# A change to a kernel

A Trainium2 kernel in raw Bass. Each change is traced through the code before it is run; then its result is given, and at the end why.

## The inputs

From the reference program:

~~~python
D_MODEL = 1024
BATCH = 1
SEQ = 256
DEPTH = 1
HEAD_DIM = 64
ROT_DIM = HEAD_DIM // 4
ROPE_THETA = 500000.0
NORM_EPS = 1e-6
NEG_INF = -1e30
BIG = 1e30
A_HEADS = 8
A_BLOCK = 256
A_TOPK = 3
A_QBLOCK = 64
B_HEADS = 8
B_KV_HEADS = 2
B_GROUP = B_HEADS // B_KV_HEADS
CMP_LEN = 32
CMP_STRIDE = 16
CMP_HIDDEN = 256
SLC_BLOCK = 64
SLC_TOPN = 16
WINDOW = 512
B_QBLOCK = 64
PEER_HEADS = 8
PEER_NKEYS = 128
PEER_N = PEER_NKEYS * PEER_NKEYS
PEER_QDIM = 256
PEER_HALF = PEER_QDIM // 2
PEER_TOPK = 16
PEER_CHUNK = 128
A_WIDTH = A_HEADS * HEAD_DIM
B_WIDTH = B_HEADS * HEAD_DIM
B_KV_WIDTH = B_KV_HEADS * HEAD_DIM
N_BRANCH = 2
IN_COLS = 3 * A_WIDTH + B_WIDTH + 6 * B_KV_WIDTH + 3 * B_HEADS + N_BRANCH * D_MODEL
DEPTH_2 = 2
N_MIXERS = 2
N_ATTN_LAYERS = (DEPTH_2 + 1) // 2
N_POOL_LAYERS = DEPTH_2 // 2
GRID_W = 64
EPS = 1e-6
N_HEADS = D_MODEL // HEAD_DIM
N_KV_HEADS = 4
GQA_GROUP = N_HEADS // N_KV_HEADS
Q_BLOCK = 128
ROPE_THETA_2 = 10000.0
ROPE_PAIRS = HEAD_DIM // 4
def setup_inputs(seed=0):
    out = dict(first_inputs(seed))
    for name, value in second_inputs(seed + 1).items():
        if name != "x":
            out[name + "_2"] = value
    return out
def setup_inputs(seed=0):
    import zlib
    import numpy as np
    out = dict(_drawn_inputs(seed))
    spreads = {}
    factors = {'b_merge': 2.994,
     'a_q_g': 4.592,
     'a_k_g': 3.921,
     'b_q_g': 3.898,
     'b_kc_g': 6.066,
     'b_ks_g': 5.519,
     'b_kw_g': 5.397,
     'cmp_pos_k': 4.72,
     'cmp_k_b1': 8.0,
     'cmp_k_b2': 8.0,
     'cmp_v_b1': 5.614,
     'cmp_v_b2': 3.386,
     'attn_norm_2': 4.946,
     'attn_q_gain_2': 8.0,
     'attn_k_gain_2': 7.574,
     'xattn_norm_2': 7.773,
     'mem_norm_2': 5.405,
     'ffn_conv_b_2': 3.004}
    for name, (base, spread) in spreads.items():
        noise = np.random.default_rng([zlib.crc32(name.encode()), seed]).standard_normal(out[name].shape)
        drawn = base * np.exp(spread * noise) if base else spread * noise
        out[name] = __import__('jax').numpy.asarray(drawn.astype(out[name].dtype))
    for name, factor in factors.items():
        out[name] = (out[name] * factor).astype(out[name].dtype)
    return out
~~~

## The kernel

This version passes the check below. Parts that the changes do not touch are left out, as marked.

~~~python
from contextlib import ExitStack
import numpy as np
import concourse.bass as bass
from concourse import mybir
F32 = mybir.dt.float32
F32R = mybir.dt.float32r
U32 = mybir.dt.uint32
BF16 = mybir.dt.bfloat16
ALU = mybir.AluOpType
ACT = mybir.ActivationFunctionType
AXX = mybir.AxisListType.X
P = 128
S = 256
T = S // P
D = 1024
KD = D // P
HD = 64
NEG = -1e30
LOW = -3.0e38
EPS = 1e-6
A_HEADS = B_HEADS = 8
KV_HEADS = 2
N_NORMED = 28
NORMED = N_NORMED * HD
AV, VS, VW, KC, VC, BG = NORMED, NORMED + 512, NORMED + 640, NORMED + 768, NORMED + 896, NORMED + 1024
PROJ = BG + 3 * B_HEADS
N_WIN = -(-PROJ // 512)
CMP_LEN, CMP_STRIDE, CMP_HID = 32, 16, 256
N_CMP = (S - CMP_LEN) // CMP_STRIDE + 1
PEER_HEADS, NKEYS, TOPK = 8, 128, 16
DEPTH2 = 2
N_HEADS, N_KV = 16, 4
# ... lines 33 to 39 left out
RAW = 8
# ... lines 41 to 100 left out
    return who, sum(1 for _, w in GROUPS[:q + 1] if w == who)
NORMS = ["norm1", "mem", "norm2", "attn", "x0", "ffn0", "pool", "x1", "ffn1", "final"]
TURNS = ["norm1", "norm2", "mem0", "mem1", "attn", "x0", "ffn0", "x1", "ffn1"]
GAINS_OF = TURNS + ["pool"]
WIDE = ["out", "xv0", "peer", "xv1", "wo", "xo0", "ffd0", "xo1", "ffd1"]
JOBS = {"ab": 0, "self": 24, "x0": 40, "x1": 44}
class Columns:
    def __init__(self, at=0):
        self.at = at
# ... lines 110 to 113 left out
IDENT, EPSC, GAINS, IOTA = SM.take(P), SM.take(1), SM.take(len(GAINS_OF) * KD), SM.take(NKEYS)
# ... lines 115 to 119 left out
MASK, CMASK, CANY, CPOS = L1.take(T * S), L1.take(T * N_CMP), L1.take(T), L1.take(2 * 16)
CB1, CB2, CW2, KCG = L1.take(2 * CMP_HID), L1.take(2 * HD), L1.take(2 * 2 * HD), L1.take(HD)
def block_stack(nc: bass.Bass, x, mem, weights, expert_u, expert_v, small, layer1, band, wide_gains, out):
    with ExitStack() as ctx:
        def sb(name, shape, dt=F32):
            return ctx.enter_context(nc.sbuf_tensor(name, shape, dt))
        def sem(name):
            return ctx.enter_context(nc.semaphore(name))
        smalls = sb("smalls", [P, SM.at])
        stat = sb("stat", [P, 8])
        att = sb("att", [P, 3, 4, T])
# ... lines 131 to 144 left out
        PS = [ctx.enter_context(nc.psum_tensor(f"bank{b}", [P, 512], F32)) for b in range(8)]
        ident = smalls[:, IDENT]
# ... lines 147 to 153 left out
        def tensor(scope, name, *dims, dt=F32):
            return scope.enter_context(nc.sbuf_tensor(name, [P, *dims], dt))
        def area(t, cols, *dims, dt=None):
            v = t[:, cols.take(int(np.prod(dims)))]
            if dt is not None:
                v = v.bitcast(dt)
            names = " ".join(f"d{i}" for i in range(len(dims)))
            sizes = {f"d{i}": d for i, d in enumerate(dims)}
            return v.rearrange(f"p ({names}) -> p {names}", **sizes) if len(dims) > 1 else v
        def f32(ap):
            return ap.bitcast(F32)
        first = ExitStack()
        raw1a = tensor(first, "raw1a", 4, UNIT_COLS)
        X1 = tensor(first, "X1", T, D)
        layer = ExitStack()
        mgate = tensor(layer, "mgate", KD, 2, S)
        H1 = mgate[:, 0:4, :, :].rearrange("p k b s -> p (k b s)").rearrange("p (t d) -> p t d", t=T)
        projv = tensor(layer, "projv", T, PROJ - NORMED)
        yT = tensor(layer, "yT", 2, 2, 4, S, dt=F32R)
        inner = ExitStack()
# ... lines 174 to 184 stand in the diff
        rtmp1 = area(attn1, c, 4, T, N_NORMED, 8)
        c.at = 20 * S
        blocks = area(attn1, c, 2, 16, 2, N_CMP)
        c.at = 20 * S + 2048
        consts1 = area(attn1, c, L1.at)
        gate3 = area(attn1, c, T, 3 * B_HEADS)
        hstat1 = area(attn1, c, 3, T, N_NORMED)
        hid = area(attn1, c, 2, CMP_HID)
        hidT = area(attn1, c, 2, 2, 2 * N_CMP)
        kvc = area(attn1, c, 2, KV_HEADS, HD)
# ... lines 195 to 206 left out
        mask = consts1[:, MASK].rearrange("p (t n) -> p t n", t=T)
# ... lines 208 to 267 left out
        kxT = kv_in[:, 0, :].rearrange("p (k s) -> p k s", k=KD)
# ... lines 269 to 273 left out
        oT = tensor(inner, "oT", 2, KD, S, dt=F32R)
# ... lines 275 to 291 left out
        def head_block(n, end, src, sq, st):
            width = min(512, end - 512 * n)
# ... lines 294 to 299 left out
        park = nc.dram_tensor("parked", (7, P, 2048), F32).ap()
        def sb_raw(u):
            slot = u % RAW
# ... lines 303 to 305 left out
        in_x, in_x2 = [sem(f"in_x{t}") for t in range(T)], sem("in_x_again")
        in_small, in_more, in_layer1 = sem("in_small"), sem("in_more"), sem("in_layer1")
        in_mem, in_band, in_wide, in_kv = sem("in_mem"), sem("in_band"), sem("in_wide"), sem("in_kv")
        w_landed = [sem(f"w_landed{s}") for s in range(RAW)]
        w_hi, w_freed = sem("w_hi_made"), sem("w_freed")
        w_lo_alone, ropeg_made = sem("w_lo_odd_by_vector"), sem("rope_gains_made")
        w_lo_even, w_lo_odd, w_lo_choice = sem("w_lo_by_vector"), sem("w_lo_by_pool"), sem("w_lo_even_by_pool")
        u_landed = [sem(f"u_landed{s}") for s in range(2)]
        v_landed = [sem(f"v_landed{s}") for s in range(2)]
        u_hi, u_lo, v_hi, v_lo = sem("u_hi_made"), sem("u_lo_made"), sem("v_hi_made"), sem("v_lo_made")
        x_parked, k_parked, v_parked = sem("x_parked"), sem("k_parked"), [sem(f"v_parked{t}") for t in range(T)]
        m_parked, in_memT = sem("memT_parked"), sem("in_memT")
        first_v_landed = [sem(f"first_v_landed{n}") for n in range(4)]
        hT_made, hT_moved = sem("hT_made"), sem("hT_moved")
        early_landed = [sem(f"early_landed{n}") for n in range(BEFORE + 2)]
        bank_full = sem("bank_full")
        bank_freed = {"a": sem("bank_freed_by_scalar"), "d": sem("bank_freed_by_vector")}
        norm_sq, norm_root, norm_h, norm_t = sem("norm_sq"), sem("norm_root"), sem("norm_h"), sem("norm_t")
# ... lines 324 to 330 stand in the diff
        s_full, s_max, s_exp, s_prob = sem("scores_full"), sem("scores_max"), sem("scores_exp"), sem("scores_prob")
        t_full, t_out, y_full = sem("probsT_full"), sem("probsT_out"), sem("y_full")
        gate_less, gate_exp, ex_done = sem("gate_less"), sem("gate_exp"), sem("experts_done")
        hot_by_d, hot_by_p, hot_by_a = sem("hot_by_vector"), sem("hot_by_pool"), sem("hot_by_scalar")
        ones_made = sem("ones_made")
        hot_full, hot_out = sem("hot_full"), sem("hot_out")
        a_full, a_gelu, a_mul, a_hi = sem("a_full"), sem("a_gelu"), sem("a_times_gates"), sem("a_hi_made")
        a_w, a_v = sem("a_weighted"), sem("a_times_v")
        conv_a, conv_d, conv_s, conv_m = sem("conv_mid"), sem("conv_sum"), sem("conv_silu"), sem("conv_mul")
        pool_hi, pool_lo = sem("pool_hi"), sem("pool_lo")
        pool_done, final_h = sem("pool_done"), sem("final_h")
        chain = sem("vector_chain")
        stored = [sem(f"stored{n}") for n in range(2 * T)]
        def bank(name):
            return PS[4 + GROUP[name] % RING]
        def wait_full(eng, name):
            eng.wait_ge(bank_full, sum(1 for n, _ in GROUPS[:GROUP[name] + 1] if n[0] not in ("ya", "yb", "y2", "pt2", "yx")))
        def wait_freed(eng, name):
            who, count = freed(GROUP[name])
            if who == "t":
                eng.wait_ge(t_out, JOBS["self"] + 2 * (name[1] + 1))
            else:
                eng.wait_ge(bank_freed[who], count)
# ... lines 354 to 381 left out
        def units_to(name):
            kind, at = name[0], name[1:]
            last = {
# ... lines 385 to 391 left out
        def units_of_turn(name):
            first = {"norm1": ("win", 0, 0), "norm2": ("wq", 0), "attn": ("xk", 1, 6), "x": ("xq",), "ffn": ("ffu",)}
            key = first.get(name) or first.get(name[:-1])
            return UNIT[key if name in first else key + (int(name[-1]), 0)] + 3 if key else 0
        def split_word(name):
            return (name[:-1], int(name[-1])) if name[-1].isdigit() else (name,)
        def tok(t):
            return slice(t * P, (t + 1) * P)
        def heads_v(at, h):
# ... lines 401 to 421 stand in the diff
                    kv = 2 * (p // 4) + i
                    vat = (N_HEADS + N_KV + kv) * HD
                    yield dict(
# ... lines 425 to 438 stand in the diff
        def turned_blocks(use):
            if use == "ab":
                return [(0, 0, 0), (0, 1, P), (1, 1, 2 * P)]
            return [(kt, t, kt * S + t * P) for kt in range(T) for t in range(T)]
        def value_products(use, job):
            if job["y"][0] == "yb":
                return [(1, 2 * P, P, P, False, False), (0, 0, S, 0, False, True)]
# ... lines 446 to 451 stand in the diff
            "ab": (list(a_jobs()) + list(b_jobs()), SMx, Pr, PT),
            "self": (list(self_jobs()), None, Pr2, PT2), "x0": (list(cross_jobs(0)), None, Pr2, PT2),
            "x1": (list(cross_jobs(1)), None, Pr2, PT2),
# ... lines 455 to 468 left out
        def _(sp):
# ... lines 470 to 487 left out
            def load_early(e):
                at, n, _ = early_raw(e)
# ... lines 490 to 577 left out
        def _(pe):
            state = {"frees": 0}
            def mm(out, lhsT, rhs, start, stop, **kw):
                ins = pe.matmul(out, lhsT, rhs, start=start, stop=stop, **kw)
                if state["frees"]:
                    ins.then_inc(w_freed, 1)
                    state["frees"] = 0
                return ins
# ... lines 586 to 596 left out
            def open_bank(name):
                q = GROUP[name]
                if q >= RING:
                    wait_freed(pe, GROUPS[q - RING][0])
                return PS[4 + q % RING]
# ... lines 602 to 626 left out
            def token_major(kind, blocks, src, fresh, last_width=512):
                for n in range(blocks):
                    banks = [open_bank((kind, n, t)) for t in range(T)]
                    width = last_width if n == blocks - 1 else 512
# ... lines 631 to 639 left out
            def wide(name, unit, src, kt, ready):
                if WIDE.index(name):
                    wait_wide(pe, WIDE[WIDE.index(name) - 1])
                def products(k, w, t):
# ... lines 644 to 656 left out
                last = weights_of(*unit, kt - 1)
                frees, state["frees"] = state["frees"], 0
                products(kt - 1, last, 0).then_inc(wide_done, 1)
                products(kt - 2, w, 1)
                state["frees"] = frees
                products(kt - 1, last, 1).then_inc(wide_done, 1)
            def turn_compressed():
                pe.wait_ge(cmp_prob, 1)
                for m in range(4):
                    b = open_bank(("pct", m))
                    for s in range(2):
                        for t in range(T):
                            ins = pe.transpose(b[0:N_CMP, s * S + t * P:s * S + (t + 1) * P],
                                               scmp[:, (2 * m + s) * T + t, 0:N_CMP], ident)
                    ins.then_inc(bank_full, 1)
            def attention(use):
                jobs, _, Pb, Tb = USES[use]
                j0, n = JOBS[use], len(jobs)
                for step in range(n + 3):
                    if step < n:
                        job, j = jobs[step], j0 + step
                        if step >= 2:
                            pe.wait_ge(s_exp, j - 1)
# ... lines 680 to 687 stand in the diff
                        pe.wait_ge(s_prob, j + 1)
                        if step >= 4:
                            pe.wait_ge(t_out, j - 1)
                        for kt, t, at in turned_blocks(use):
                            ins = pe.transpose(PS[2 + j % 2][:, at:at + P], Pb[:, j % 3, t, kt * P:(kt + 1) * P], ident)
# ... lines 693 to 726 stand in the diff
                        for i in range(2):
                            j = j0 + 2 * (step - 1) + i
                            pe.wait_ge(s_prob, j + 1)
# ... lines 730 to 746 stand in the diff
            token_major("win", N_WIN, HT, "norm1", PROJ - 512 * (N_WIN - 1))
            for kv, at in enumerate((KC, VC)):
                b = open_bank(("win2", kv))
                wait_freed(pe, ("win", N_WIN - 1, 0))
                wait_freed(pe, ("win", N_WIN - 1, 1))
                for g in range(KV_HEADS):
# ... lines 753 to 768 left out
                    w = tiles_of(weights_of("cmp", kv, q), k=4)
# ... lines 770 to 807 left out
            wait_freed(pe, ("qkt", 3))
            wait_freed(pe, ("kcT",))
            for h in range(B_HEADS):
                g, r = h // 4, h % 4
                if r == 0:
                    b = open_bank(("scmp", g))
                for t in range(T):
                    ins = mm(b[:, (2 * r + t) * 16:(2 * r + t) * 16 + N_CMP], qkT[HD * g:HD * g + HD, 4 + r, tok(t)],
                             kcT[HD * g:HD * g + HD, 0:N_CMP], True, True)
# ... lines 817 to 824 stand in the diff
                w = tiles_of(weights_of("up", f), k=8)
                for br in range(2):
                    for k in range(4):
                        ins = mm3(b[:, br * S:(br + 1) * S], lambda a: w(a)[:, 4 * br + k, :],
                                  lambda c: yT[:, c, br, k, :], k == 0, k == 3)
# ... lines 830 to 863 left out
            for m in range(3):
                b = open_bank(("et", m))
                for t in range(T):
                    src = ex[:, m, t, :] if m < 2 else tvk[:, t, :, :].rearrange("p k h -> p (k h)")
# ... lines 868 to 982 left out
        def _(pool):
# ... lines 984 to 1025 left out
        def _(act):
# ... lines 1027 to 1036 left out
            def full(name):
                split_to(units_to(name) + 3)
                wait_full(act, name)
            def norm_sums(name, src, H, ready):
# ... lines 1041 to 1045 left out
                for t in range(T):
                    ready(t)
                    act.activation(H[:, t, :], src[:, t, :], ACT.Square, accum_out=stat[:, t:t + 1]).then_inc(norm_sq, 1)
# ... lines 1049 to 1053 left out
            def norm_out(name, dst):
                i, n = TURNS.index(name), GAINS_OF.index(name)
                for b in range(4):
                    act.wait_ge(norm_t, 4 * i + b + 1)
                    for c in (2 * b, 2 * b + 1):
                        act.activation(dst[:, 0, c, :], PS[b][:, (c % 2) * S:(c % 2 + 1) * S], ACT.Copy,
                                       scale=gains[:, n, c:c + 1]).then_inc(norm_a, 1)
            def copy_bank(name, dst, width=512, rows=P, scale=1.0):
                full(name)
                src = bank(name)[0:rows, 0:width]
# ... lines 1064 to 1074 stand in the diff
                act.activation(sq, hd, ACT.Square).then_inc(head_sq, 1)
                split_to(ahead)
# ... lines 1077 to 1083 stand in the diff
                        j = j0 + step
                        act.wait_ge(s_max, j + 1)
# ... lines 1086 to 1111 stand in the diff
                            j = j0 + 2 * step + i
                            act.wait_ge(s_max, j + 1)
# ... lines 1114 to 1122 stand in the diff
                            j = j0 + 2 * (step - 1) + i
# ... lines 1124 to 1132 stand in the diff
            act.dma_start(smalls[:, 0:SMALL1], small[:, 0:SMALL1]).then_inc(in_small, 16)
            act.wait_ge(in_small, 16)
            norm_sums("norm1", X1, H1, lambda t: act.wait_ge(in_x[t], 16))
            split_to(3)
            norm_out("norm1", HT)
            for n in range(N_WIN):
                full(("win", n, 1))
                for dst, cols in win_parts(n, 1):
                    ins = act.activation(dst, bank(("win", n, 1))[:, cols], ACT.Copy)
                ins.then_inc(bank_freed["a"], 1)
# ... lines 1143 to 1146 left out
            act.activation(gate3, projv[:, :, BG - NORMED:PROJ - NORMED], ACT.Sigmoid).then_inc(gate3_done, 1)
            act.wait_ge(in_more, 16)
            def merge_gates(gs):
                for g in gs:
# ... lines 1151 to 1155 left out
                    ins.then_inc(bank_freed["a"], 1)
            merge_gates(range(4))
            split_to(units_to(("hid", 1)) + 3)
            for kv in range(2):
                wait_freed(act, ("hid", kv))
                act.activation(hid[0:2 * N_CMP, kv, :], hid[0:2 * N_CMP, kv, :], ACT.Gelu_apprx_tanh).then_inc(cmp_gelu, 1)
            merge_gates([4])
            merge_gates([5])
            split_to(units_to(("mg", 6)))
            act.wait_ge(cmp_sum, 1)
            act.activation(cst[0:N_CMP, 1, :], cst[0:N_CMP, 0, :], ACT.Sqrt, bias=eps[0:N_CMP], scale=1.0 / HD).then_inc(cmp_root, 1)
# ... lines 1167 to 1179 stand in the diff
            split_to(UNIT["out", 4])
            norm_sums("mem", memN, Hp, lambda t: act.wait_ge(in_mem, 16))
            split_to(units_to(("out",)) + 2)
            norm_sums("norm2", X1, Hp, after_wide("out"))
# ... lines 1184 to 1313 left out
            for i in range(DEPTH2):
                if i:
                    norm_sums("pool", X2, H2, after_wide("ffd0"))
                    split_to(UNIT["pool", 0] + 3)
                    for g in range(4):
                        full(("pm", g))
                        for c in range(2):
                            ct = 2 * g + c
                            ins = act.activation(oT[:, 0, ct, :], bank(("pm", g))[:, c * S:(c + 1) * S], ACT.Copy,
                                                 scale=gains[:, GAINS_OF.index("pool"), ct:ct + 1])
# ... lines 1324 to 1339 left out
                for f in range(NF + 1):
                    if f < NF:
# ... lines 1342 to 1344 left out
                        for c in range(2):
                            w = conv[:, i, c * NF + f, :]
                            ins = act.activation(cv[:, f % 2, c, :], bank(("ffu", i, f))[:, c * S:(c + 1) * S], ACT.Identity,
                                                 bias=w[:, 3:4], scale=w[:, 1:2])
# ... lines 1349 to 1356 left out
        def _(dve):
# ... lines 1358 to 1365 left out
            def full(name):
                split_to(units_to(name) + 3)
                wait_full(dve, name)
            def link(ins):
                ins.then_inc(chain, 1)
                links[0] += 1
                dve.wait_ge(chain, links[0])
# ... lines 1373 to 1389 left out
            def copy_bank(name, dst, src):
                full(name)
                dve.tensor_copy(dst, src).then_inc(bank_freed["d"], 1)
# ... lines 1393 to 1472 left out
            def compressed_softmax():
                dve.wait_ge(cmp_exp, 1)
                link(dve.tensor_reduce(cred[:, 1, :], sc3, AXX, ALU.add))
                link(dve.reciprocal(cred[:, 2, :], cred[:, 1, :]))
                r2 = cred[:, 2, :].rearrange("p (h t) -> p h t", t=T)
                link(dve.tensor_tensor(r2, r2, cany.unsqueeze(1).to_broadcast([P, 8, T]), ALU.mult))
                dve.wait_ge(gate3_done, 1)
# ... lines 1480 to 1486 stand in the diff
                        j = j0 + step
# ... lines 1488 to 1524 stand in the diff
                        for i in range(2):
# ... lines 1526 to 1547 stand in the diff
            norm_out("norm1", HT)
            dve.wait_ge(in_more, 16)
            hg = smalls[:, HG1].rearrange("p (n d) -> p n d", n=5)
            kinds = [[(8, hg[:, 0, :])], [(8, hg[:, 1, :])], [(8, hg[:, 2, :])], [(2, hg[:, 3, :]), (2, hg[:, 4, :])]]
            for n in range(N_WIN):
                full(("win", n, 0))
                for dst, cols in win_parts(n, 0):
                    ins = dve.tensor_copy(dst, bank(("win", n, 0))[:, cols])
# ... lines 1556 to 1563 stand in the diff
                for g in range(KV_HEADS):
                    for kh in range(2):
                        src = bank(("win2", kv))[:, g * P + 8 * kh:g * P + 8 * kh + 8 * N_CMP]
                        pos = cpos[:, kv, 8 * kh:8 * kh + 8].unsqueeze(2).to_broadcast([P, 8, N_CMP])
                        ins = dve.tensor_tensor(blocks[:, kv, 8 * kh:8 * kh + 8, g, :],
                                                src.rearrange("p (n k) -> p k n", k=8), pos, ALU.add)
                ins.then_inc(bank_freed["d"], 1)
# ... lines 1571 to 1573 left out
            for kv in range(2):
                full(("hid", kv))
                dve.tensor_tensor(hid[0:2 * N_CMP, kv, :], bank(("hid", kv))[0:2 * N_CMP, 0:CMP_HID],
                                  cb1[0:2 * N_CMP, kv, :], ALU.add).then_inc(bank_freed["d"], 1)
# ... lines 1578 to 1582 left out
            for kv in range(2):
                full(("c2", kv))
                dve.tensor_tensor(kvc[w, kv, :, :], bank(("c2", kv))[w, 0:2 * HD].rearrange("p (g d) -> p g d", g=2),
                                  cb2[w, kv, :].unsqueeze(1).to_broadcast([N_CMP, 2, HD]), ALU.add).then_inc(bank_freed["d"], 1)
            wait_freed(dve, ("c2", 0))
            link(dve.tensor_tensor(ctmp[w, 0, :, :], kvc[w, 0, :, :], kvc[w, 0, :, :], ALU.mult))
            dve.tensor_reduce(cst[w, 0, :], ctmp[w, 0, :, :], AXX, ALU.add).then_inc(cmp_sum, 1)
# ... lines 1590 to 1594 left out
            dve.tensor_tensor(kvc[w, 0, :, :], kvc[w, 0, :, :], kcg[w].unsqueeze(1).to_broadcast([N_CMP, 2, HD]),
                              ALU.mult).then_inc(cmp_key, 1)
# ... lines 1597 to 1599 left out
            for g in range(KV_HEADS):
                full(("scmp", g))
                src = bank(("scmp", g))[:, 0:4 * T * 16].rearrange("p (r t n) -> p r t n", r=4, t=T)[:, :, :, w]
                dve.tensor_tensor(sc4[:, 4 * g:4 * g + 4], src, cmask.unsqueeze(1).to_broadcast([P, 4, T, N_CMP]),
                                  ALU.add).then_inc(bank_freed["d"], 1)
            wait_freed(dve, ("scmp", 1))
# ... lines 1606 to 1612 stand in the diff
                dve.tensor_tensor(tmp, bank(("up", f))[:, :].rearrange("p (b n) -> p b n", b=2), mgate[:, f, :, :],
                                  ALU.mult).then_inc(bank_freed["d"], 1)
                wait_freed(dve, ("up", f))
                link(dve.tensor_tensor(tmp[:, 0, :], tmp[:, 0, :], tmp[:, 1, :], ALU.add))
# ... lines 1617 to 1651 left out
            def pick():
# ... lines 1653 to 1663 left out
                for s in range(2):
                    half = slice(s * T * P, (s + 1) * T * P)
# ... lines 1666 to 1724 left out
            def v_second_part(e, s):
                dve.wait_ge(v_hi, e + 1)
                src = v_raw(e) if isinstance(e, int) else raw0[:, 2 + s, :]
# ... lines 1728 to 1805 left out
                            dve.tensor_tensor(tmp, bank(("py", t, g2))[:, :], wideg[:, 0, cols],
                                              ALU.mult).then_inc(bank_freed["d"], 1)
# ... lines 1808 to 1856 left out
def rows(w, n, k):
    full = np.zeros((w.shape[0], n), np.float32)
    full[:, :w.shape[1]] = w
    return full.reshape(-1, k, P, n).transpose(0, 2, 1, 3).reshape(-1, P, k * n)
def weight_arrays(a):
    w_in = a["w_in"][0]
    at = np.cumsum([0, 512, 512, 512, 512, 128, 128, 128, 128, 128, 128, 24])
    aq, ak, av, bq, kc, vc, ks, vs, kw, vw, bg = (w_in[:, at[i]:at[i + 1]] for i in range(11))
    first = np.concatenate([aq, pairs(bq, 1, 8, 2), ak, ks, kw, av, vs, vw, kc, vc, bg], axis=1)
# ... lines 1866 to 1895 left out
def tables():
# ... lines 1897 to 1907 left out
    seen = ends[None, :] <= tokens[:, None]
# ... lines 1909 to 1917 left out
    flat = lambda v: np.asarray(v, np.float32).reshape(P, -1)
# ... lines 1919 to 1959 left out
~~~

## The check

Each version is built for the chip and then run in the instruction-level simulator with its race detector on. The run must end, and the outputs must be finite and agree with the reference within bounds. A version can fail by a data race, a semaphore race, a deadlock, NaN or inf, wrong values, a read of memory that it has not written, or a refusal by the build. The simulator fills memory that was never written with NaN and refuses most reads of bytes that still belong to an earlier tile. The race detector takes semaphore waits and drains, with what follows from them, as order. Queue order serves between TensorE's matmuls and transposes, except in the row-tile case below; on another engine it does not order a compute instruction's write after an earlier compute instruction's read, whatever the distance. It also counts as data races, when nothing orders them, two engines on one PSUM bank and 32-partition quadrant, reads included; two matmuls from different row tiles of one tiling mode into one bank and quadrant; and two Pool instructions in which different Q7 cores both read or both write the same 16 partitions, the cores being counted from each operand's start partition. A wait on an engine's compute instruction covers its earlier compute instructions. Most reads of SBUF or PSUM bytes last written under another tensor's name are refused, padding included.

## Change 1, to the kernel above

~~~diff
--- before.py
+++ after.py
@@ -174,11 +174,11 @@
         projq = tensor(inner, "projq", T, NORMED)
         c = Columns()
         projq_flat = projq[:, :, :].rearrange("p t n -> p (t n)")
-        SMx, Pr, PT = area(projq_flat, c, 2, T, S), area(projq_flat, c, 3, T, S), area(projq_flat, c, 2, T, S)
+        Pr, PT = area(projq_flat, c, 4, T, S), area(projq_flat, c, 2, T, S)
         blocksT = tensor(inner, "blocksT", 2, 2, 16, 2, N_CMP, dt=F32R)
         attn1 = tensor(inner, "attn1", 20 * S + 2048 + L1.at + 2000)
         c = Columns()
-        qkT = area(attn1, c, 20, S)
+        qkT, SMx = area(attn1, c, 14, S), area(attn1, c, 2, T, S)
         sq1 = attn1[:, 0:2 * T * 512].rearrange("p (b t n) -> p b t n", b=2, t=T)
         pcT = area(attn1, c, B_HEADS, S)
         c.at = 20 * S
@@ -324,7 +324,7 @@
         norm_a, norm_d = sem("norm_hi_by_scalar"), sem("norm_lo_by_vector")
         wide_done, wide_out = sem("wide_done"), sem("wide_out")
         head_sq, head_sum, head_root, head_done = sem("head_sq"), sem("head_sum"), sem("head_root"), sem("head_done")
-        pads, y_hi = sem("key_pads_zeroed"), sem("y_hi")
+        y_hi = sem("y_hi")
         gate3_done, blocks_done, merged_done = sem("gate3_done"), sem("blocks_done"), sem("merged_done")
         cmp_gelu, cmp_sum, cmp_root = sem("cmp_gelu"), sem("cmp_sum"), sem("cmp_root")
         cmp_key, cmp_less, cmp_exp, cmp_prob = sem("cmp_key"), sem("cmp_less"), sem("cmp_exp"), sem("cmp_prob")
@@ -401,21 +401,23 @@
             return slice(at - NORMED + h * HD, at - NORMED + (h + 1) * HD)
         def a_jobs():
             for h in range(A_HEADS):
+                half = slice(HD * (h % 2), HD * (h % 2) + HD)
                 yield dict(
-                    q=lambda t, h=h: [qkT[:, h // 2, tok(t)]], k=[qkT[:, 8 + h, :]], gate=None,
-                    v=lambda kt, h=h: [projv[:, kt, heads_v(AV, h)]], rows=slice(HD * (h % 2), HD * (h % 2) + HD), cmp=None,
-                    y=("ya", h // 2), first=True, last=h % 2 == 1, dest=[yT[:, :, 0, h // 2, :]])
+                    q=lambda t, h=h, half=half: qkT[half, h // 2, tok(t)], k=qkT[half, 8 + h // 2, :], gate=None,
+                    v=lambda kt, h=h: projv[:, kt, heads_v(AV, h)], rows=half, cmp=None,
+                    y=("ya", h // 2), first=True, last=h % 2 == 1, dest=yT[:, :, 0, h // 2, :])
         def b_jobs():
             for r in range(4):
-                for g in range(KV_HEADS):
-                    h = 4 * g + r
-                    for j, (slot, vat) in enumerate(((16, VS), (18, VW))):
+                for j, vat in enumerate((VS, VW)):
+                    for g in range(KV_HEADS):
+                        h = 4 * g + r
+                        half = slice(HD * g, HD * g + HD)
                         yield dict(
-                            q=lambda t, r=r: [qkT[:, 4 + r, tok(t)]], k=[qkT[:, slot + g, :]],
+                            q=lambda t, r=r, half=half: qkT[half, 4 + r, tok(t)], k=qkT[half, 12 + j, :],
                             gate=lambda t, h=h, j=j: gate3[:, t, 3 * h + 1 + j:3 * h + 2 + j],
-                            v=lambda kt, g=g, vat=vat: [projv[:, kt, heads_v(vat, g)]], rows=slice(HD * g, HD * g + HD),
+                            v=lambda kt, g=g, vat=vat: projv[:, kt, heads_v(vat, g)], rows=half,
                             cmp=(g, h) if j == 0 else None, y=("yb", r), first=j == 0, last=(g, j) == (1, 1),
-                            dest=[yT[:, :, 1, r, :]])
+                            dest=yT[:, :, 1, r, :])
         def self_jobs():
             for p in range(8):
                 for i in range(2):
@@ -425,14 +427,14 @@
                         scale=hstat2[:, 2, :, 2 * p + i],
                         q=lambda t, p=p, i=i: qkT2[HD * i:HD * i + HD, p, tok(t)], k=qkT2[HD * i:HD * i + HD, 8 + p // 4, :],
                         v=lambda kt, vat=vat: qkv[:, kt, vat:vat + HD], rows=slice(HD * i, HD * i + HD),
-                        y=("y2", p), dest=oT[:, :, p, :])
+                        cmp=None, gate=None, y=("y2", p), first=True, last=i == 1, dest=oT[:, :, p, :])
         def cross_jobs(i):
             for h in range(X_HEADS):
                 yield dict(
                     q=lambda t, h=h: [qxT[:, 2 * h + d, tok(t)] for d in range(2)],
-                    k=[kxT[:, 2 * h + d, :] for d in range(2)], gate=None,
+                    k=[kxT[:, 2 * h + d, :] for d in range(2)],
                     v=lambda kt, h=h: [vx[:, kt, (2 * h + d) * P:(2 * h + d + 1) * P] for d in range(2)],
-                    rows=slice(0, P), cmp=None, y=("yx", i, h), first=True, last=True,
+                    y=("yx", i, h),
                     dest=[oT[:, :, 2 * h, :], oT[:, :, 2 * h + 1, :]])
         def seen(use, t):
             return (t + 1) * P if use == "ab" else S
@@ -446,6 +448,12 @@
             if use == "ab":
                 return [(kt, at, P, t * P, kt == 0, kt == t) for kt, t, at in turned_blocks(use)]
             return [(kt, kt * S, S, 0, kt == 0, kt == T - 1) for kt in range(T)]
+        def pair_bank(use, j):
+            return PS[j % 2] if use == "ab" else PS[j % 4]
+        def turned_bank(use, j):
+            return PS[2 + j % 2] if use == "ab" else bank(("pt2", j % 2))
+        def outputs_to(use, j):
+            return (0 if use == "ab" else 8) + sum(job["last"] for job in USES[use][0][:j - JOBS[use] + 1])
         def flat(ap):
             return ap.rearrange("p a b -> p (a b)")
         USES = {
@@ -680,8 +688,7 @@
                         for t in range(T):
                             qs = job["q"](t)
                             for d, q in enumerate(qs):
-                                w = seen(use, t)
-                                ins = mm(PS[j % 2][:, t * S:t * S + w], q, job["k"][d][:, 0:w], d == 0, d == len(qs) - 1)
+                                ins = mm(PS[j % 2][:, t * S:(t + 1) * S], q, job["k"][d], d == 0, d == len(qs) - 1)
                         ins.then_inc(s_full, 1)
                     if 2 <= step <= n + 1:
                         j = j0 + step - 2
@@ -693,34 +700,27 @@
                         ins.then_inc(t_full, 1)
                     if step >= 3:
                         job, j = jobs[step - 3], j0 + step - 3
-                        if (use, step - 3) == ("ab", A_HEADS):
-                            turn_compressed()
-                        if step == 3 or jobs[step - 4]["y"] != job["y"]:
-                            b = open_bank(job["y"])
-                        if job["cmp"] is not None:
-                            g, h = job["cmp"]
-                            wait_freed(pe, ("pct", h // 2))
-                            mm(b[job["rows"], 0:S], kvc[0:N_CMP, 1, g, :], pcT[0:N_CMP, h, :], True, False)
+                        b = open_bank(job["y"])
                         pe.wait_ge(t_out, j + 1)
-                        first = job["first"] and job["cmp"] is None
-                        last = job["y"][0] != "yb" or job["cmp"] is None
                         for d in range(len(job["dest"])):
-                            for kt, at, width, to, start, stop in value_products(use, job):
-                                ins = mm(b[job["rows"], d * S + to:d * S + to + width], job["v"](kt)[d],
-                                         flat(Tb[:, j % 2, :, :])[:, at:at + width], first and start, last and stop)
+                            for kt in range(T):
+                                ins = mm(b[:, d * S:(d + 1) * S], job["v"](kt)[d], Tb[:, j % 2, kt, :], kt == 0, kt == T - 1)
                         ins.then_inc(y_full, 1)
             def attention_by_pairs(use):
-                jobs, _, Pb, Tb = USES[use]
+                jobs, Sb, Pb, Tb = USES[use]
                 j0, n = JOBS[use], len(jobs) // 2
                 for step in range(n + 2):
                     if step < n:
                         j = j0 + 2 * step
-                        if step >= 2:
+                        if Sb is not None and step >= 1:
+                            pe.wait_ge(s_max, j)
+                        if Sb is None and step >= 2:
                             pe.wait_ge(s_exp, j - 2)
                         for t in range(T):
+                            w = seen(use, t)
                             for i in range(2):
                                 job = jobs[2 * step + i]
-                                ins = mm(PS[(j + i) % 4][:, t * S:(t + 1) * S], job["q"](t), job["k"], True, True)
+                                ins = mm(pair_bank(use, j + i)[:, t * S:t * S + w], job["q"](t), job["k"][:, 0:w], True, True)
                                 if t == T - 1:
                                     ins.then_inc(s_full, 1)
                     if 1 <= step <= n:
@@ -730,17 +730,28 @@
                             if step >= 2:
                                 pe.wait_ge(t_out, j - 1)
                             for kt, t, at in turned_blocks(use):
-                                ins = pe.transpose(bank(("pt2", i))[:, at:at + P], Pb[:, j % 4, t, kt * P:(kt + 1) * P], ident)
+                                ins = pe.transpose(turned_bank(use, j)[:, at:at + P], Pb[:, j % 4, t, kt * P:(kt + 1) * P], ident)
                             ins.then_inc(t_full, 1)
                     if step >= 2:
-                        j = j0 + 2 * (step - 2)
-                        b = open_bank(jobs[2 * (step - 2)]["y"])
+                        pair, j = jobs[2 * (step - 2):2 * (step - 1)], j0 + 2 * (step - 2)
+                        if (use, step - 2) == ("ab", A_HEADS // 2):
+                            turn_compressed()
+                        if pair[0]["first"]:
+                            b = open_bank(pair[0]["y"])
+                        for job in pair:
+                            if job["cmp"] is not None:
+                                g, h = job["cmp"]
+                                wait_freed(pe, ("pct", h // 2))
+                                mm(b[job["rows"], 0:S], kvc[0:N_CMP, 1, g, :], pcT[0:N_CMP, h, :], True, False)
                         pe.wait_ge(t_out, j + 2)
-                        for kt in range(T):
-                            for i in range(2):
-                                job = jobs[2 * (step - 2) + i]
-                                ins = mm(b[job["rows"], 0:S], job["v"](kt), Tb[:, (j + i) % 2, kt, :], kt == 0, kt == T - 1)
-                                if kt == T - 1:
+                        products = value_products(use, pair[0])
+                        for kt, at, width, to, start, stop in products:
+                            for i, job in enumerate(pair):
+                                first = job["first"] and job["cmp"] is None
+                                last = job["y"][0] != "yb" or job["cmp"] is None
+                                ins = mm(b[job["rows"], to:to + width], job["v"](kt), flat(Tb[:, (j + i) % 2, :, :])[:, at:at + width],
+                                         first and start, last and stop)
+                                if (kt, at) == products[-1][:2]:
                                     ins.then_inc(y_full, 1)
             pe.wait_ge(in_small, 16)
             turn("norm1", H1)
@@ -817,8 +828,7 @@
                 if r == 3:
                     ins.then_inc(bank_full, 1)
             wait_freed(pe, ("qkt", 6))
-            pe.wait_ge(pads, 1)
-            attention("ab")
+            attention_by_pairs("ab")
             wait_freed(pe, ("yb", 3))
             for f in range(KD):
                 b = open_bank(("up", f))
@@ -1064,11 +1074,6 @@
                 if len(dst.shape) == 3:
                     src = src.rearrange("p (a b) -> p a b", a=dst.shape[1])
                 act.activation(dst, src, ACT.Copy, scale=scale).then_inc(bank_freed["a"], 1)
-            def copy_keys(name, dst):
-                full(name)
-                src = bank(name)[:, :].rearrange("p (a b) -> p a b", a=2)
-                act.activation(dst[0:HD, 0:4:2, :], src[0:HD], ACT.Copy)
-                act.activation(dst[HD:P, 1:4:2, :], src[HD:P], ACT.Copy).then_inc(bank_freed["a"], 1)
             def head_roots(k, group, hd, sq, st, ahead=0):
                 for t in range(T):
                     wait_freed(act, group + (t,))
@@ -1077,7 +1082,7 @@
                 act.wait_ge(head_sum, k + 1)
                 act.activation(st[1], st[0], ACT.Sqrt, bias=eps, scale=1.0 / HD).then_inc(head_root, 1)
             def attention(use):
-                jobs, Sb, Pb, Tb = USES[use]
+                jobs, _, Pb, Tb = USES[use]
                 j0, n = JOBS[use], len(jobs)
                 for step in range(n + 2):
                     if step < n:
@@ -1086,26 +1091,19 @@
                         if step >= 3:
                             act.wait_ge(t_full, j - 2)
                         for t in range(T):
-                            w = seen(use, t)
-                            src = Sb[:, j % 2, t, 0:w] if Sb is not None else PS[j % 2][:, t * S:(t + 1) * S]
-                            scale = -1.0 if Sb is not None else 1.0
-                            ins = act.activation(Pb[:, j % 3, t, 0:w], src, ACT.Exp, bias=att[:, 0, j % 4, t:t + 1],
-                                                 scale=scale, accum_out=att[:, 1, j % 4, t:t + 1])
+                            ins = act.activation(Pb[:, j % 3, t, :], PS[j % 2][:, t * S:(t + 1) * S], ACT.Exp, bias=att[:, 0, j % 4, t:t + 1],
+                                                 scale=1.0, accum_out=att[:, 1, j % 4, t:t + 1])
                         ins.then_inc(s_exp, 1)
                     if step >= 2:
                         j = j0 + step - 2
                         act.wait_ge(t_full, j + 1)
                         if step >= 4:
                             act.wait_ge(y_full, j - 1)
-                        n_out = P * len(turned_blocks(use))
-                        act.activation(Tb[:, j % 2, :, :].rearrange("p a b -> p (a b)")[:, 0:n_out],
-                                       PS[2 + j % 2][:, 0:n_out], ACT.Copy).then_inc(t_out, 1)
-                    if (use, step - 3) == ("ab", A_HEADS):
-                        for m in range(4):
-                            copy_bank(("pct", m), pcT[0:N_CMP, 2 * m:2 * m + 2, :], rows=N_CMP)
+                        act.activation(flat(Tb[:, j % 2, :, :]), PS[2 + j % 2][:, :], ACT.Copy).then_inc(t_out, 1)
             def attention_by_pairs(use):
-                jobs, _, Pb, Tb = USES[use]
+                jobs, Sb, Pb, Tb = USES[use]
                 j0, n = JOBS[use], len(jobs) // 2
+                n_out = P * len(turned_blocks(use))
                 for step in range(n + 2):
                     if step < n:
                         for i in range(2):
@@ -1114,9 +1112,11 @@
                             if step >= 2:
                                 act.wait_ge(t_full, j - 3)
                             for t in range(T):
-                                ins = act.activation(Pb[:, j % 4, t, :], PS[j % 4][:, t * S:(t + 1) * S], ACT.Exp,
-                                                     bias=att[:, 0, j % 4, t:t + 1], scale=jobs[2 * step + i]["scale"][:, t:t + 1],
-                                                     accum_out=att[:, 1, j % 4, t:t + 1])
+                                w = seen(use, t)
+                                src = Sb[:, i, t, 0:w] if Sb is not None else pair_bank(use, j)[:, t * S:(t + 1) * S]
+                                scale = -1.0 if Sb is not None else jobs[2 * step + i]["scale"][:, t:t + 1]
+                                ins = act.activation(Pb[:, j % 4, t, 0:w], src, ACT.Exp, bias=att[:, 0, j % 4, t:t + 1],
+                                                     scale=scale, accum_out=att[:, 1, j % 4, t:t + 1])
                             ins.then_inc(s_exp, 1)
                     if 1 <= step <= n:
                         for i in range(2):
@@ -1124,9 +1124,12 @@
                             act.wait_ge(t_full, j + 1)
                             if step >= 2:
                                 act.wait_ge(y_full, j - 1)
-                            act.activation(Tb[:, j % 2, :, :].rearrange("p a b -> p (a b)"), bank(("pt2", i))[:, :],
+                            act.activation(flat(Tb[:, j % 2, :, :])[:, 0:n_out], turned_bank(use, j)[:, 0:n_out],
                                            ACT.Copy).then_inc(t_out, 1)
-                    if step >= 2:
+                    if (use, step - 2) == ("ab", A_HEADS // 2):
+                        for m in range(4):
+                            copy_bank(("pct", m), pcT[0:N_CMP, 2 * m:2 * m + 2, :], rows=N_CMP)
+                    if step >= 2 and jobs[2 * (step - 2) + 1]["last"]:
                         job, j = jobs[2 * (step - 2)], j0 + 2 * (step - 2)
                         act.wait_ge(y_full, j + 2)
                         act.activation(job["dest"][:, 0, :], bank(job["y"])[:, 0:S], ACT.Copy).then_inc(y_hi, 1)
@@ -1167,13 +1170,10 @@
             merge_gates([6])
             merge_gates([7])
             for m in range(7):
-                if m < 4:
-                    copy_bank(("qkt", m), qkT[:, 2 * m:2 * m + 2, :], scale=HD ** -0.5)
-                else:
-                    copy_keys(("qkt", m), qkT[:, 8 + 4 * (m - 4):12 + 4 * (m - 4), :])
+                copy_bank(("qkt", m), qkT[:, 2 * m:2 * m + 2, :], scale=HD ** -0.5 if m < 4 else 1.0)
             act.wait_ge(cmp_less, 1)
             act.activation(scmp[:, :, 0:N_CMP], scmp[:, :, 0:N_CMP], ACT.Exp).then_inc(cmp_exp, 1)
-            attention("ab")
+            attention_by_pairs("ab")
             split_to(UNIT["out", 0] + 3)
             act.wait_ge(merged_done, KD)
             act.dma_start(memN[:, :, :], mem.rearrange(tokens_first, p=P)).then_inc(in_mem, 16)
@@ -1480,7 +1480,7 @@
                 link(dve.tensor_tensor(r2, r2, gate3.rearrange("p t (h b) -> p h t b", b=3)[:, :, :, 0], ALU.mult))
                 dve.tensor_tensor(sc3, sc3, cred[:, 2, :].unsqueeze(2).to_broadcast([P, 16, N_CMP]), ALU.mult).then_inc(cmp_prob, 1)
             def attention(use):
-                jobs, Sb, Pb, Tb = USES[use]
+                jobs, _, Pb, Tb = USES[use]
                 j0, n = JOBS[use], len(jobs)
                 for step in range(n + 4):
                     if step < n:
@@ -1488,37 +1488,24 @@
                         dve.wait_ge(s_full, j + 1)
                         if step >= 2:
                             dve.wait_ge(s_exp, j - 1)
-                        less = att[:, 0, j % 4, :]
-                        b = PS[j % 2][:, :].rearrange("p (t n) -> p t n", t=T)
-                        if Sb is not None:
-                            for t in range(T):
-                                w = seen(use, t)
-                                ins = dve.tensor_tensor_reduce(Sb[:, j % 2, t, 0:w], b[:, t, 0:w], mask[:, t, 0:w], -1.0, -LOW,
-                                                               ALU.add, ALU.min, less[:, t:t + 1])
-                        else:
-                            ins = dve.tensor_reduce(less, b, AXX, ALU.max, negate=True)
-                        ins.then_inc(s_max, 1)
+                        dve.tensor_reduce(att[:, 0, j % 4, :], PS[j % 2][:, :].rearrange("p (t n) -> p t n", t=T), AXX, ALU.max,
+                                          negate=True).then_inc(s_max, 1)
                     if 1 <= step <= n:
-                        job, j = jobs[step - 1], j0 + step - 1
+                        j = j0 + step - 1
                         dve.wait_ge(s_exp, j + 1)
                         link(dve.reciprocal(att[:, 2, j % 4, :], att[:, 1, j % 4, :]))
                         for t in range(T):
-                            r, p = att[:, 2, j % 4, t:t + 1], Pb[:, j % 3, t, 0:seen(use, t)]
-                            if job["gate"] is None:
-                                ins = dve.tensor_scalar(p, p, r, None, ALU.mult)
-                            else:
-                                ins = dve.tensor_scalar(p, p, r, job["gate"](t), ALU.mult, ALU.mult)
+                            p = Pb[:, j % 3, t, :]
+                            ins = dve.tensor_scalar(p, p, att[:, 2, j % 4, t:t + 1], None, ALU.mult)
                         ins.then_inc(s_prob, 1)
-                    if (use, step) == ("ab", 2):
-                        compressed_softmax()
-                    if step >= 4 and jobs[step - 4]["last"]:
+                    if step >= 4:
                         job, j = jobs[step - 4], j0 + step - 4
                         dve.wait_ge(y_full, j + 1)
                         for d, dest in enumerate(job["dest"]):
                             ins = parts(dest[:, 0, :], dest[:, 1, :], bank(job["y"])[:, d * S:(d + 1) * S])
                         ins.then_inc(bank_freed["d"], 1)
             def attention_by_pairs(use):
-                jobs, _, Pb, Tb = USES[use]
+                jobs, Sb, Pb, Tb = USES[use]
                 j0, n = JOBS[use], len(jobs) // 2
                 for step in range(n + 3):
                     if step < n:
@@ -1526,22 +1513,35 @@
                             j = j0 + 2 * step + i
                             dve.wait_ge(s_full, j + 1)
                             less = att[:, 0, j % 4, :]
-                            link(dve.tensor_reduce(less, PS[j % 4][:, :].rearrange("p (t n) -> p t n", t=T), AXX, ALU.max, negate=True))
-                            dve.tensor_tensor(less, less, jobs[2 * step + i]["scale"], ALU.mult).then_inc(s_max, 1)
-                    if step >= 3:
+                            b = pair_bank(use, j)[:, :].rearrange("p (t n) -> p t n", t=T)
+                            if Sb is not None:
+                                for t in range(T):
+                                    w = seen(use, t)
+                                    ins = dve.tensor_tensor_reduce(Sb[:, i, t, 0:w], b[:, t, 0:w], mask[:, t, 0:w], -1.0, -LOW,
+                                                                   ALU.add, ALU.min, less[:, t:t + 1])
+                            else:
+                                link(dve.tensor_reduce(less, b, AXX, ALU.max, negate=True))
+                                ins = dve.tensor_tensor(less, less, jobs[2 * step + i]["scale"], ALU.mult)
+                            ins.then_inc(s_max, 1)
+                    if step >= 3 and jobs[2 * (step - 3) + 1]["last"]:
                         job = jobs[2 * (step - 3)]
-                        dve.wait_ge(y_hi, step - 2)
+                        dve.wait_ge(y_hi, outputs_to(use, j0 + 2 * (step - 3) + 1))
                         dve.tensor_tensor(job["dest"][:, 1, :], bank(job["y"])[:, 0:S], f32(job["dest"][:, 0, :]),
                                           ALU.subtract).then_inc(bank_freed["d"], 1)
                     if step < n:
                         for i in range(2):
-                            j = j0 + 2 * step + i
+                            job, j = jobs[2 * step + i], j0 + 2 * step + i
                             dve.wait_ge(s_exp, j + 1)
                             link(dve.reciprocal(att[:, 2, j % 4, :], att[:, 1, j % 4, :]))
                             for t in range(T):
-                                p = Pb[:, j % 4, t, :]
-                                ins = dve.tensor_scalar(p, p, att[:, 2, j % 4, t:t + 1], None, ALU.mult)
+                                r, p = att[:, 2, j % 4, t:t + 1], Pb[:, j % 4, t, 0:seen(use, t)]
+                                if job["gate"] is None:
+                                    ins = dve.tensor_scalar(p, p, r, None, ALU.mult)
+                                else:
+                                    ins = dve.tensor_scalar(p, p, r, job["gate"](t), ALU.mult, ALU.mult)
                             ins.then_inc(s_prob, 1)
+                    if (use, step) == ("ab", 1):
+                        compressed_softmax()
             dve.wait_ge(in_small, 16)
             norm_scale("norm1", X1, H1)
             split_to(3)
@@ -1556,8 +1556,6 @@
                 ins.then_inc(bank_freed["d"], 1)
                 if n < 4:
                     head_norm(n, *head_block1(n), kinds[n], rope_first, units_to(("win", n, 0)))
-            dve.memset(qkT[HD:P, 8:20:2, :], 0.0)
-            dve.memset(qkT[0:HD, 9:20:2, :], 0.0).then_inc(pads, 1)
             dve.wait_ge(in_layer1, 16)
             for kv in range(2):
                 full(("win2", kv))
@@ -1606,7 +1604,7 @@
             link(dve.tensor_reduce(cred[:, 0, :], sc3, AXX, ALU.max))
             dve.tensor_tensor(sc3, sc3, cred[:, 0, :].unsqueeze(2).to_broadcast([P, 16, N_CMP]), ALU.subtract)\
                .then_inc(cmp_less, 1)
-            attention("ab")
+            attention_by_pairs("ab")
             for f in range(KD):
                 full(("up", f))
                 tmp = uptmp[:, f % 2, :, :]
~~~

### Trace

Step 1. Hunks in order.
- Layout: `SMx` moves from `projq` to `attn1` behind a 14-slot `qkT`; `Pr` grows to 4 slots.
- Semaphores: `pads` goes.
- `a_jobs`/`b_jobs`: half-partition q/k, single operands instead of lists, new b order (r, j, g). `self_jobs` gains cmp/gate/first/last; cross jobs lose keys.
- New helpers `pair_bank`, `turned_bank`, `outputs_to`.
- PE `attention`: stripped to cross use. PE `attention_by_pairs`: handles "ab" with banks 0-3, `turn_compressed`, and the compressed product.
- PE main: no `pads` wait, pairs call.
- ACT: `copy_keys` removed; the pct copies move into `attention_by_pairs`; `qkt` copies become uniform.
- DVE: masked max, gates and `compressed_softmax` move into pairs; the two memsets go.

Step 2. Layout in `attn1`. `qkT` takes columns 0-3583, `SMx` 3584-4607, `pcT` then 4608-6655. Does `pcT` reach `consts1`, at 20*256+2048 = 7168? No. `sq1` ends at 2048. In `projq`, 2048+1024 = 3072 of 3584 columns. Space is fine and the tensor names stay the same as the writers' names.

Step 3. Key slots. Seven `qkt` groups of two give 14 slots: a-queries 0-3, b-queries 4-7, a-keys 8-11, ks 12, kw 13. Head h=5 uses rows 64-127 of slots 2 and 10; b uses `12 + j` with rows 64*g. Both q and k start at the same partition. No zero padding is read any more, so dropping the memsets and `pads` loses nothing needed.

Step 4. Could two row tiles meet in one bank? Jobs with rows 0-63 have even j and go to `PS[0]`; rows 64-127 have odd j and go to `PS[1]`. In b the order g=0, g=1 keeps this. Value products contract over 128 partitions and differ only in output columns (rows 0-63 and 64-127 of PSUM), so their quadrants are separate and the `first_mm` clearing per quadrant described on the Trainium skill's PSUM page does not mix them.

Step 5. Accumulation for yb. The VS pair opens the bank, each compressed product starts its own two quadrants, then VS adds with start False; the VW pair has `first` False and keeps b. Stop comes on kt=0 of VW. Values look right for this part.

Step 6. Reuse of banks and slots.
- Scores: pair s waits `s_max >= 2s`, so both score banks of pair s-1 were read.
- `SMx[:, i]`: rewritten after the previous step's `s_exp` waits.
- `Pb` slot j%4: ACT waits `t_full >= j-3`, which covers job j-4. That wait also follows `s_prob`, so DVE's own reads of `att[:, 2]` are ordered.
- Banks 2 and 3: `t_out >= j-1` covers job j-2.

Step 7. First trips. At step 0 PE issues scores 0 and 1; DVE, ACT, and DVE again reach `s_prob` 2. At step 1 PE turns jobs 0 and 1, and ACT copies them without a `y_full` wait. At step 2 ACT's copy of job 2 waits `y_full >= 1`; PE at step 2 multiplies pair 0 after `t_out >= 2`, raising `y_full` to 2. So in step s ACT's turned copies depend on PE's products of the same step s. That is harmless as long as those products do not need anything ACT issues later in step s.

Step 8. Counts of `y_hi`: ACT increments once per pair with `last`: pairs 0-3 give 1-4, then pairs 5, 7, 9, 11 give 5-8. `outputs_to("ab", 7)` is 4, and self begins at 9 through the offset 8. Consistent.

Step 9. Middle trip, step 6, where pair 4 is the first b pair (`A_HEADS // 2` = 4).
- PE: scores of pair 6 wait `s_max >= 12`, given by DVE step 5. Then jobs 10 and 11 are turned, so `t_full` reaches 12. Then `turn_compressed()` waits `cmp_prob >= 1`, given at the end of DVE step 1, and opens the pct banks. The ya3 bank is freed by DVE step 6 after `y_hi >= 4`, which ACT gave at step 5. So PE gets through the pct transposes.
- PE next: `open_bank(("yb", 0))` and, without relying on RING, `wait_freed(pe, ("pct", h // 2))` with h=0, that is pct 0. Only afterwards come the products of jobs 8 and 9.

Step 10. Who frees pct 0? `copy_bank(("pct", m), ...)` on ACT increments `bank_freed["a"]`, and it now stands at `(use, step - 2) == ("ab", A_HEADS // 2)`, ACT step 6. What precedes it on ACT in step 6? The exps of jobs 12 and 13 (`t_full >= 9` and 10, met), then the turned copies with j = 2*5+i = 10, 11: `act.wait_ge(t_full, j + 1)` is met, and `act.wait_ge(y_full, j - 1)` asks `y_full >= 9`.

Step 11. How far is `y_full`? One increment per job. PE steps 2-5 finished pairs 0-3, giving 8. The ninth comes from the last product of job 8, in PE step 6 behind the pct 0 wait. ACT's queue is in order, so the pct copies cannot pass the waiting turned copy. The loop is: PE waits for ACT's pct 0 copy; ACT waits for `y_full` 9 from PE.

Step 12. Does another increment break it? `y_full` is incremented only by the value products, and in "ab" it starts from 0. The required "a" count includes pct 0 itself, so earlier frees fall one short. In the old schedule ACT at step 11 copied job 9 with `y_full >= 8`, satisfied by job 7's products before the compressed turn. The pair schedule shortened that distance.

Step 13. Remaining places. DVE step 6 completes; step 7 then waits for scores PE never issues, so it stalls too. Self attention has no pct block and the cross path is unchanged in its waits; neither is reached.

Step 14. Weighing: layout, row tiles, counts and slot reuse close. The circular wait at step 6 between PE and ACT holds on every schedule. No race or bad read was found ahead of it. The forecast is a deadlock.

Verdict before the run: it deadlocks (chance of passing: 3 in 100).

### Result

The version deadlocked.

~~~text
DeadlockException: Deadlock detected!
simulate(): machine quiescent with 19 timeline(s) still parked — deadlock:
  core 0 I-11912: parked on SemWait { wait: SyncWait { sync_type: semaphore, id: 181, ant_name: Some("scores_full"), wait_mode: sem_ge_imm, wait_value: Some(15), wait_reg: None }, receive_overhead_ns: 7 }
  core 0 I-14574: parked on SemWait { wait: SyncWait { sync_type: semaphore, id: 123, ant_name: Some("w_lo_by_pool"), wait_mode: sem_ge_reg, wait_value: None, wait_reg: Some("SP_tmp_89") }, receive_overhead_ns: 0 }
  core 0 I-1772: parked on SemWait { wait: SyncWait { sync_type: semaphore, id: 156, ant_name: Some("bank_freed_by_scalar"), wait_mode: sem_ge_imm, wait_value: Some(22), wait_reg: None }, receive_overhead_ns: 12 }
[cut]
~~~

## Trying a fix

Step 11 found this loop. `scores_full` 15 is DVE's wait in step 7 for job 14. `bank_freed_by_scalar` 22 fits pct 0, assuming 6 win, 8 gate and 7 `qkt` frees. The message is cut. ACT's pct copies must precede its `y_full` 9 wait.

~~~diff
--- before.py
+++ after.py
@@ -1119,4 +1119,7 @@
                                                      scale=scale, accum_out=att[:, 1, j % 4, t:t + 1])
                             ins.then_inc(s_exp, 1)
+                    if (use, step - 2) == ("ab", A_HEADS // 2):
+                        for m in range(4):
+                            copy_bank(("pct", m), pcT[0:N_CMP, 2 * m:2 * m + 2, :], rows=N_CMP)
                     if 1 <= step <= n:
                         for i in range(2):
@@ -1127,7 +1130,4 @@
                             act.activation(flat(Tb[:, j % 2, :, :])[:, 0:n_out], turned_bank(use, j)[:, 0:n_out],
                                            ACT.Copy).then_inc(t_out, 1)
-                    if (use, step - 2) == ("ab", A_HEADS // 2):
-                        for m in range(4):
-                            copy_bank(("pct", m), pcT[0:N_CMP, 2 * m:2 * m + 2, :], rows=N_CMP)
                     if step >= 2 and jobs[2 * (step - 2) + 1]["last"]:
                         job, j = jobs[2 * (step - 2)], j0 + 2 * (step - 2)
~~~

In step 6 ACT now copies all four pct banks after the exps of jobs 12 and 13. PE reaches those transposes with `t_out` 10 from ACT step 5 and ya3 freed through `y_hi` 4. It then raises `y_full` to 10, and the turned copies follow. No count changes. The remaining risk is a second fault in the moved columns or in left-out users of `attn1` and `projq`, which the deadlock may have hidden. Chance of passing: 85 in 100.

The patched version passed the check.

The pass confirms that the loop is gone and that no second fault shows in the simulator; the patched version was not run on a chip. The patch cures the fault by order alone, with no count changed. The turned copies of jobs 10 and 11 now stand behind the four pct copies. The count of scalar frees in the try assumes that no left-out line adds one. No other printed place needs mending.

## Why change 1 failed

The rule comes from the code: an engine must not place a wait ahead of the work that the increment for that wait depends on. Before the change the pct copies also stood behind a `y_full` wait, but that wait asked only for products that PE had issued before `turn_compressed()`. A chip would hang too, since its engines meet the same semaphore waits in program order (not run).

The trace in hindsight. The forecast was right, by the real cause. Steps 9 to 11 decided it, and their counts hold when recounted: `s_max` 12, `t_full` 12 and `y_hi` 4 at step 9, 9 and 10 for the exps at step 10, `y_full` 8 at step 11, and the old schedule's wait for 8 at step 12.

The result bears out step 13's claim that DVE stalls at its step 7. Step 12's "fall one short" agrees with the message: the printed scalar frees before pct 0 give 21 against the reported 22, assuming no left-out line adds a free. The pass of the patched version supports the layout, row-tile and slot findings of steps 2 to 8 as far as the simulator checks them.

To carry over. When the schedule of a software pipeline changes, as here from single jobs to pairs, recheck each one-off block in its new step: on the engine that frees a bank or raises any other count, list every wait placed before that increment, and see whether the increment it waits for comes only after another engine has passed its wait for that free or count.
